# A change to a kernel

A Trainium2 kernel in Tile. Each change is traced through the code before it is run; then its result is given, and at the end why.

## The inputs

From the reference program:

~~~python
D_MODEL = 1024
BATCH = 1
SEQ = 256
DEPTH = 2
DEC_BATCH = 8
DEC_SEQ = 4
PAST_LEN = 2048
PAGE_SIZE = 128
HEAD_DIM = 128
DN_HEADS = 4
DN_DK = HEAD_DIM
DN_DV = HEAD_DIM
DN_QKV = 2 * DN_HEADS * DN_DK + DN_HEADS * DN_DV
CONV_W = 4
RET_HEADS = 4
RET_DK = HEAD_DIM
RET_DV = HEAD_DIM
RET_WIDTH = RET_HEADS * RET_DV
ROPE_BASE = 10000.0
ML_HEADS = 4
ML_DK = HEAD_DIM
ML_DV = HEAD_DIM
ML_WIDTH = ML_HEADS * ML_DV
D_FF = 4 * D_MODEL
CHUNK = 64
DEEPNORM_ALPHA = (2 * DEPTH) ** 0.25
DEEPNORM_BETA = (8 * DEPTH) ** -0.25
LN_EPS = 1e-5
RMS_EPS = 1e-6
PROJ_SIZES = (DN_QKV, DN_HEADS * DN_DV, DN_HEADS, DN_HEADS,
              RET_HEADS * RET_DK, RET_HEADS * RET_DK, RET_WIDTH, RET_WIDTH,
              ML_HEADS * ML_DK, ML_HEADS * ML_DK, ML_WIDTH, ML_WIDTH, ML_HEADS, ML_HEADS,
              3 * D_MODEL)
PROJ_WIDTH = sum(PROJ_SIZES)
kernel_name = 'hybrid_deltanet_retention_mlstm_step'
~~~

The reference program's inputs, by name, type and shape:

~~~text
x_prompt: float32 [1, 256, 1024]
x_sample: float32 [8, 4, 1024]
state_dn_conv: float32 [2, 8, 3, 1536]
state_dn_S: float32 [2, 8, 4, 128, 128]
state_ret_R: float32 [2, 8, 4, 128, 128]
state_ml_C: float32 [2, 8, 4, 128, 128]
state_ml_n: float32 [2, 8, 4, 128]
state_ml_m: float32 [2, 8, 4]
w_in: float32 [2, 1024, 9232]
dn_conv_w: float32 [2, 4, 1536]
dn_A_log: float32 [2, 4]
dn_dt_bias: float32 [2, 4]
dn_norm_w: float32 [2, 128]
ml_i_bias: float32 [2, 4]
ml_f_bias: float32 [2, 4]
ml_norm_w: float32 [2, 512]
w_br_a: float32 [2, 512, 1024]
w_br_b: float32 [2, 512, 1024]
w_br_c: float32 [2, 512, 1024]
w_out: float32 [2, 1024, 1024]
ln1_g: float32 [2, 1024]
ln1_b: float32 [2, 1024]
w_ff1: float32 [2, 1024, 4096]
w_ff2: float32 [2, 4096, 1024]
ln2_g: float32 [2, 1024]
ln2_b: float32 [2, 1024]
~~~

## The kernel

This version passes the check below. Parts that the changes do not touch are left out, as marked.

~~~python
from contextlib import nullcontext
import numpy as np
import concourse.bass as bass
import concourse.tile as tile
from concourse import mybir
from concourse._compat import with_exitstack
F32 = mybir.dt.float32
F32R = mybir.dt.float32r
BF16 = mybir.dt.bfloat16
I32 = mybir.dt.int32
AF = mybir.ActivationFunctionType
ALU = mybir.AluOpType
AX = mybir.AxisListType
PSUM = bass.MemoryType.PSUM
DRAM = bass.MemoryType.DRAM
AHEAD_IN = (0, 0, 0, 0, 1, 2, 3, 4, 5)
AHEAD_FF = (0, 0, 0, 0, 0, 0, 0, 0, 5)
GROUP = 3
FILL_C = (3, 3, 2, 3)
FILL_T = (12, 8, 8)
FILL_M = (4, 4, 4)
FILL_Q = (72, 8, 8, 2)
FILL_X = (8, 11, 10, 9, 8, 8, 10, 10, 9)
P = 128
D = 1024
T = 288
TP = 256
NB = 8
NS = 4
H = 4
L = 2
DFF = 4096
ALPHA = (2 * L) ** 0.25
LN_EPS = 1e-5
RMS_EPS = 1e-6
PAST = 2048
BIG = 1e30
SEG = {}
# ... lines 39 to 44 left out
CVW = 315
SB0 = 259
CONST = {}
_W = 0
# ... lines 49 to 54 left out
CONST_W = _W
def host_consts():
    c = np.zeros((P, CONST_W), np.float32)
    def put(n, a):
        o, s = CONST[n]
        c[:, o:o + s] = a
# ... lines 61 to 63 left out
    pos = np.concatenate([np.arange(TP), np.tile(PAST + np.arange(NS), NB)]).astype(np.float32)
# ... lines 65 to 69 left out
    ks = float(P) ** -0.5
# ... lines 71 to 117 left out
    for i, (hi, lo) in enumerate((((0, 2), (1,)), ((0, 1), (2,)))):
# ... lines 119 to 139 left out
    eye16 = np.tile(np.eye(16, dtype=np.float32).reshape(1, 256), (72, 1))
    return c, m.reshape(P, -1), sel, lgam, np.eye(P, dtype=np.float32), eye16
CHUNKS = ("dq", "dk", "dv", "z", "rq", "rk", "rv", "rg", "mq", "mk", "mv", "mo", "g")
# ... lines 143 to 147 left out
VECS = {}
_V = 0
# ... lines 150 to 153 left out
VEC_W = _V
def tiles_of(w, kt, cw):
    l, k, n = w.shape
    w = w.reshape(l, k // (kt * P), kt, P, n // cw, cw)
    return np.ascontiguousarray(w.transpose(0, 1, 4, 3, 2, 5)).reshape(l, k // (kt * P), n // cw, P, kt * cw)
# ... lines 159 to 166 left out
    gw = np.concatenate([w[:, :, SEG[n]:SEG[n] + 4] for n in ("beta", "mf", "decay", "mi")]
                        + [np.zeros((L, D, 16), np.float32)], axis=2)
# ... lines 169 to 177 left out
        st = i[n].reshape(L, 4, 8, P, P).transpose(0, 1, 3, 2, 4)
# ... lines 179 to 182 left out
    def put(n, a):
        o, s = VECS[n]
        v[:, :, o:o + s] = a
# ... lines 186 to 199 left out
    c, m, sel, _, eye, eye16 = host_consts()
    d.update({"c_f32": c, "c_msk": m, "c_sel": sel, "c_id": eye, "c_eye": eye16})
    return d
OUTS = (("y", (P, 8 * T)), ("o_conv", (L, P, 12 * 27)), ("p_S", (L, P, 512)), ("p_R", (L, P, 512)),
# ... lines 204 to 211 left out
    ps = [asc(r[k].reshape(L, P, H, P).transpose(0, 2, 1, 3)).reshape(L, 1, H, P, P) for k in ("p_S", "p_R", "p_C")]
# ... lines 213 to 220 left out
def tile_trunk(ctx, tc, a):
    nc = tc.nc
    GAM4 = host_consts()[3]
    V, S, G, PE, SP = nc.vector, nc.scalar, nc.gpsimd, nc.tensor, nc.sync
    def pool(name, bufs, **k):
        return ctx.enter_context(tc.tile_pool(name=name, bufs=bufs, **k))
# ... lines 227 to 237 left out
    def nm(s):
        cnt[0] += 1
        return f"{s}_{cnt[0]}"
    def B(name, dt=F32):
        return bp.tile([P, 1260], dt, tag="B", name=nm(name))
    def u9(tl):
        return tl[:, :1152].rearrange("p (u s) -> p u s", s=P)
    def h4(tl):
        return tl[:, :1152].rearrange("p (h t) -> p h t", t=T)
    def HT(name, dt=F32):
        return hp.tile([P, 512], dt, tag="H", name=nm(name))
    def R(name, dt=F32):
        return rp.tile([P, T], dt, tag="R", name=nm(name))
    def PX(name):
        return pmx.tile([P, 512], F32, tag="px", name=nm(name))
    def PM(name):
        return pmm.tile([P, 512], F32, tag="pm", name=nm(name))
    def K(name, *shape, dt=F32, bufs=None):
        kw = {} if bufs is None else {"bufs": bufs}
        return kp.tile([P] + list(shape), dt, tag=name, name=nm(name), **kw)
    XF = xp.tile([P, 8, T], F32, tag="XF", name=nm("XF"))
    XH = xp.tile([P, 8, T + 2], F32R, tag="XH", name=nm("XH"))
    XL = xp.tile([P, 8, T + 2], F32R, tag="XL", name=nm("XL"))
    ones = cp.tile([P, P], F32, name="ones")
    V.memset(ones, 1.0 / 128.0)
    QM = [cp.tile([P, H, T], F32, name=f"QM{i}") for i in range(2)]
    for m_ in QM:
        G.memset(m_, 0.0)
    RB = cp.tile([P, T], F32R, name="RB")
    V.memset(RB.bitcast(F32), 0.0)
    vec = cp.tile([P, L, VEC_W], F32, name="vec")
    ident = cp.tile([P, P], F32, name="ident")
    cst = cp.tile([P, CONST_W], F32, name="cst")
    msk = cp.tile([P, 7, P], BF16, name="msk")
    selr = cp.tile([P, 8], F32, name="selr")
    sel = cp.tile([P, 8], F32R, name="sel")
    def C(n):
        o, s_ = CONST[n]
        return cst[:, o:o + s_]
    def VEC(l, n_, i, n=1):
        o = VECS[n_][0] + i
        return vec[:, l, o:o + n]
    def split(dst_h, dst_l, src, scale=None):
        if scale is None:
            S.copy(dst_h, src)
            V.tensor_tensor(dst_l, src, dst_h.bitcast(F32), op=ALU.subtract)
        else:
            S.activation(dst_h, src, AF.Copy, scale=scale)
            V.scalar_tensor_tensor(dst_l, src, scale, dst_h.bitcast(F32), op0=ALU.mult, op1=ALU.subtract)
    class Stream:
        def __init__(self, blocks, KT):
            self.blocks, self.KT, self.after = list(blocks), KT, None
            self.ready = []
        def get(self, where="W", parts=1):
            if not self.ready:
                KT = self.KT
                sw = 1024 // KT
                r = wp.tile([P, KT, sw], F32, tag="wr", name=nm("wr"))
                blk = self.blocks.pop(0).rearrange("p (k c) -> p k c", k=KT)
                ks = [slice(i * KT // parts, (i + 1) * KT // parts) for i in range(parts)]
                for k in ks:
                    SP.dma_start(r[:, k, :], blk[:, k, :])
                if where == "W":
                    hi = wp.tile([P, KT, sw], F32R, tag="wh", name=nm("wh"), bufs=3)
                    lo = wp.tile([P, KT, sw], F32R, tag="wl", name=nm("wl"), bufs=3)
                else:
                    hi, lo = (B(n_, F32R)[:, :1024].rearrange("p (k c) -> p k c", k=KT) for n_ in ("bh", "bl"))
                for k in ks:
                    S.copy(hi[:, k, :], r[:, k, :])
                    with nullcontext() if self.after is None else tc.issue_after(self.after):
                        V.tensor_tensor(lo[:, k, :], r[:, k, :], hi[:, k, :].bitcast(F32), op=ALU.subtract)
                self.ready = [(hi[:, :, q:q + P], lo[:, :, q:q + P]) for q in range(0, sw, P)]
            return self.ready.pop(0)
    def mm3(ps, hi, lo, xh, xl, start=True, stop=True):
        KT = len(xh)
        for k in range(KT):
            PE.matmul(ps, hi[:, k, :], xh[k], start=start and k == 0, stop=False)
            PE.matmul(ps, hi[:, k, :], xl[k], start=False, stop=False)
            PE.matmul(ps, lo[:, k, :], xh[k], start=False, stop=stop and k == KT - 1)
    def mm3_group(pss, tiles, xh, xl, ks=range(8)):
        for k in ks:
            for ps, (hi, lo) in zip(pss, tiles):
                PE.matmul(ps, hi[:, k, :], xh[k], start=k == 0, stop=False)
                PE.matmul(ps, hi[:, k, :], xl[k], start=False, stop=False)
                PE.matmul(ps, lo[:, k, :], xh[k], start=False, stop=k == 7)
    def rsqrt(out, x, shape):
        f = (lambda n_: K(f"{n_}{shape[0]}", *shape))
        y, t_ = f("rsy"), f("rst")
        V.tensor_scalar(y.bitcast(I32), x.bitcast(I32), 1, None, op0=ALU.logical_shift_right)
        V.tensor_scalar(y.bitcast(I32), y.bitcast(I32), -1, 0x5F1FFFF9, op0=ALU.mult, op1=ALU.add)
        V.tensor_tensor(t_, y, y, op=ALU.mult)
        V.tensor_tensor(t_, t_, x, op=ALU.mult)
        V.tensor_scalar(t_, t_, -0.703952253, 0.703952253 * 2.38924456, op0=ALU.mult, op1=ALU.add)
        V.tensor_tensor(y, y, t_, op=ALU.mult)
        V.tensor_tensor(t_, y, y, op=ALU.mult)
        V.tensor_tensor(t_, t_, x, op=ALU.mult)
        u_ = f("rsu")
        V.tensor_scalar(u_, t_, 0.375, -1.25, op0=ALU.mult, op1=ALU.add)
        V.tensor_tensor(u_, u_, t_, op=ALU.mult)
        V.scalar_tensor_tensor(out, u_, 1.875, y, op0=ALU.add, op1=ALU.mult)
    def bc(col, n):
        return col.unsqueeze(2).to_broadcast([col.shape[0], col.shape[1], n])
    def bcm(m, n):
        return m.unsqueeze(1).to_broadcast([P, n, m.shape[1]])
    GRP = ((0, 4), (4, 8), (8, 9))
    def transpose9(src_p, src_s, evac):
        for g, (u0, u1) in enumerate(GRP):
            ps = PX("tp")
            for u in range(u0, u1):
                src = src_p(u // 4, u % 4) if u < 8 else src_s
                PE.transpose(ps[:, (u - u0) * P:(u - u0 + 1) * P], src, ident)
            evac(u0, u1, ps[:, :(u1 - u0) * P].rearrange("p (u s) -> p u s", s=P))
    ps = PX("warm")
    for _ in range(14):
        PE.matmul(ps[:, :T], RB[:, :P], RB, start=True, stop=True)
    first_st, dv_st = (Stream([a["w_in"][0, CH0[n_] + i] for i in range(4)], 8) for n_ in ("dk", "dv"))
    for q in range(4):
# ... lines 355 to 357 left out
        if q == 0:
            tiles0 = [first_st.get("B", 2)]
    def in_stream(l, seg, n):
        return Stream([a["w_in"][l, CH0[seg] + i] for i in range(n)], 8)
    def gate_weights(l):
        gw = R("gw")[:, :TP].rearrange("p (k c) -> p k c", k=8)
        SP.dma_start(gw.rearrange("p k c -> p (k c)"), a["w_gate"][l])
        return gw
    def prefetch_in(l):
        sk, sv = in_stream(l, "dk", 4), in_stream(l, "dv", 4)
        got, gw = [], []
        def at(f):
            if f == 2:
                gw.append(gate_weights(l))
            n = AHEAD_IN[f]
            while len(got) < n:
                got.append((sk if len(got) < 4 else sv).get("B"))
            return got[:GROUP], (got[GROUP:], sv, gw[0] if gw else None)
        return at
    tiles0 += [first_st.get("B", 2), first_st.get("B", 2)]
    first = [], None
    SP.dma_start(vec.rearrange("p l v -> p (l v)"), a["vec"])
    for hi, lo in tiles0:
        ps = PM("pj")
        mm3(ps[:, :T], hi, lo, [XH[:, k, :T] for k in range(8)], [XL[:, k, :T] for k in range(8)])
        first[0].append(ps[:, :T])
    first = first[0], ([first_st.get("B"), dv_st.get("B")], dv_st, gate_weights(0))
    for l in range(L):
        xh = [XH[:, k, :T] for k in range(8)]
        xl = [XL[:, k, :T] for k in range(8)]
        later = []
        def tick(n=1):
            while later and n:
                later.pop(0)()
                n -= 1
        def proj(seg, fn, st=None, done=(), n=4):
            st = in_stream(l, seg, n) if st is None else st
            for j in range(n):
                if j < len(done):
                    fn(j, done[j])
                    continue
                hi, lo = st.get()
                ps = PM("pj")
                mm3(ps[:, :T], hi, lo, xh, xl)
                fn(j, ps[:, :T])
                tick()
        class Filler:
            def __init__(self, seg, ev):
                self.st, self.ev, self.j, self.k = in_stream(l, seg, 4), ev, 0, 0
                self.done = self.then = None
# ... lines 408 to 430 left out
        def paced(fill, ms, f):
            if not ms:
                return f()
            with tc.issue_after(pe_last[0].ins):
                ins = fill(0, ms)
            with tc.issue_after(ins.ins) if ins is not None else nullcontext():
                return f()
        pe_last = [None]
        tiles, st_dv, gw = first[1]
        tiles = tiles + [st_dv.get()]
# ... lines 441 to 447 left out
        pss = [PX("pj2") for _ in tiles]
        mm3_group([p_[:, :T] for p_ in pss], tiles, xh, xl)
        pss = [p_[:, :T] for p_ in pss]
        def silu_gate(seg, fill=False):
            ZG = h4(B("ZG"))
            def ev(j, ps):
                S.activation(ZG[:, j, :], ps, AF.Tanh, scale=0.5)
                V.scalar_tensor_tensor(ZG[:, j, :], ZG[:, j, :], 1.0, ps, op0=ALU.add, op1=ALU.mult)
            if fill:
                return ZG, Filler(seg, ev)
            proj(seg, ev)
            return ZG
        def tproj(seg, scale=None, fill=False):
            X_ = h4(B(seg))
            def ev(j, ps):
                if scale is None:
                    S.copy(X_[:, j, :], ps)
                else:
                    S.activation(X_[:, j, :], ps, AF.Copy, scale=scale)
            if fill:
                return X_, Filler(seg, ev)
            proj(seg, ev)
            return X_
        def sample_of(X_, name):
            s_ = K(name, H, 32, bufs=1)
            V.tensor_copy(s_, X_[:, :, TP:T])
            return s_.rearrange("p h t -> p (h t)")
        def rotary(X_):
            Y_ = h4(B("rot"))
            SP.dma_start(Y_[0:64], X_[64:128])
            SP.dma_start(Y_[64:128], X_[0:64])
            V.tensor_tensor(X_, X_, bcm(C("cos"), 4), op=ALU.mult)
            V.tensor_tensor(Y_, Y_, bcm(C("sin"), 4), op=ALU.mult)
            V.tensor_tensor(X_, X_, Y_, op=ALU.add)
            return X_
# ... lines 483 to 485 left out
        def conv_group(gi, seg, st=None, done=()):
            CV = B("CV")
# ... lines 488 to 492 left out
            def ev(j, ps):
                S.copy(cv[:, j, 3:SB0], ps[:, :TP])
                S.copy(cvs[:, j, :, 3:7], ps[:, TP:T].rearrange("p (b t) -> p b t", t=NS))
# ... lines 496 to 500 left out
            CO = B("CO")
# ... lines 502 to 515 left out
        GT = R("GT")
        ps = PX("gate")
# ... lines 518 to 522 left out
        ps = PX("gate")
# ... lines 524 to 541 left out
        U = R("U")
        V.tensor_scalar(U, GT, C("sgn"), None, op0=ALU.mult)
        E_ = R("E")
# ... lines 545 to 547 left out
        V.tensor_scalar(den, E_, 2.0, None, op0=ALU.add)
        V.reciprocal(den, den)
        V.tensor_tensor(E_, E_, den, op=ALU.mult)
        s2 = den
        V.tensor_tensor(s2, E_, E_, op=ALU.mult)
# ... lines 553 to 556 left out
        V.scalar_tensor_tensor(pl, pl, 1.0, E_, op0=ALU.add, op1=ALU.mult)
        V.tensor_scalar(U, U, 0.0, None, op0=ALU.max)
        V.scalar_tensor_tensor(U, pl, 2.0, U, op0=ALU.mult, op1=ALU.add)
        V.tensor_scalar(U, U, sc, None, op0=ALU.mult)
        CS = R("CS")
        V.tensor_tensor_scan(CS, C("rm"), U, 0.0, op0=ALU.mult, op1=ALU.add)
        Fr, gc = CS[32:36], CS[64:68]
        IT = R("IT")
# ... lines 565 to 576 left out
        LB = R("LB")
        def s84(ap):
            return ap[:, TP:T].rearrange("p (b t) -> p b t", t=NS)
# ... lines 580 to 598 left out
        rk, fill = tproj("rk", fill=True)
        rv, fill.then = tproj("rv", fill=True)
        fill.done = lambda: rotary(rk)
# ... lines 602 to 612 left out
        ps = PX("dec")
        PE.matmul(ps[:, :64], ones, dr.rearrange("p i b h -> p (i b h)"), start=True, stop=True)
        fill(FILL_C[1])
        DEC = K("DEC", 2, 32)
        V.tensor_scalar(DEC.rearrange("p i x -> p (i x)"), ps[:, :64], 128.0, None, op0=ALU.mult)
        COL = K("COL", 8, 9)
        ps = PX("colp")
# ... lines 620 to 627 left out
        ps = PX("cols")
# ... lines 629 to 640 left out
        WX = K("WX", 2, H)
        S.activation(WX, ps[:, 2 * P:3 * P].rearrange("p (y x) -> p y x", x=32)[:, 1:3, 0:H], AF.Exp)
        EC = K("EC", 6, 9)
# ... lines 644 to 649 left out
        V.tensor_scalar(hb, beta, 0.5, None, op0=ALU.mult)
        V.tensor_tensor(be, beta, egc, op=ALU.mult)
# ... lines 652 to 654 left out
        KP, KS = u9(B("KP")), u9(B("KS"))
        def ev_k(u0, u1, ps):
            S.activation(KS[:, u0:u1], ps, AF.Square)
            if u0 < 8:
                V.tensor_tensor(KP[:, u0:u1], ps, bc(egl[:, u0:u1], P), op=ALU.mult)
# ... lines 660 to 668 left out
        V.tensor_tensor(be, be, br2, op=ALU.mult)
        V.tensor_tensor(br2, br2, beta, op=ALU.mult)
        def kt(u):
            return cs_ if u == 8 else co[:, u % 4, (u // 4) * P:(u // 4 + 1) * P]
# ... lines 673 to 679 left out
        QS = u9(B("QS"))
# ... lines 681 to 686 left out
        def mm4(name, lhs, rhs, u0=0, u1=4):
            ps = PX(name)
            for u in range(u0, u1):
                pe_last[0] = PE.matmul(ps[:, (u - u0) * P:(u - u0 + 1) * P], lhs(u), rhs(u), start=True, stop=True)
            return ps[:, :(u1 - u0) * P].rearrange("p (u s) -> p u s", s=P)
        def rowmask(base, m, c, fresh_mask=True):
            ps = PX("rm")
            if m is not None:
                PE.matmul(ps, msk[:, 0, :], bcm(msk[:, m, :], 4), start=True, stop=False)
            for h in range(H):
                PE.matmul(ps[:, h * P:(h + 1) * P], sel[:, base + h:base + h + 1].to_broadcast([P, P]),
                          RB[:, c * P:(c + 1) * P], start=m is None and h == 0, stop=h == 3)
            return ps.rearrange("p (h t) -> p h t", t=P)
        def rowmask_s(base, m):
            ps = PX("rms")
            PE.matmul(ps[:, :P], msk[:, 0, :], msk[:, m, :], start=True, stop=False)
            for h in range(H):
                PE.matmul(ps[:, 32 * h:32 * h + 32], sel[:, base + h:base + h + 1].to_broadcast([P, P]),
                          RB[:, TP:T], start=False, stop=h == 3)
            return ps[:, :P]
# ... lines 707 to 718 left out
        ps = rowmask_s(0, 4)
        S.activation(E2[:, 8], ps, AF.Exp, bias=ngc[:, 8:9])
        ps = rowmask_s(0, 5)
        S.activation(E1[:, 8], ps, AF.Exp, bias=gcol[:, 8:9], scale=-1.0)
        MM = E1
# ... lines 724 to 735 left out
        ps = PX("KQs")
        PE.matmul(ps[:, :P], cs_, cs_q, start=True, stop=True)
        V.tensor_tensor(E2[:, 8], E2[:, 8], ps[:, :P], op=ALU.mult)
        PT = E2
        md = dp.tile([P, 9, P], F32, tag=f"md{l}", name=f"md{l}")
        qd = dp.tile([8, 16, 9, 16], F32, tag=f"qd{l}", name=f"qd{l}")
        SP.dma_start(md, MM)
        MC = R("MC")[:, :256].rearrange("p (i j) -> p i j", j=16)
        XC = R("XC")[:, :256].rearrange("p (i j) -> p i j", j=16)
# ... lines 745 to 747 left out
        TC = R("TC")
        for j in range(15):
            n = 15 - j
            tv = TC[:72, :n * (j + 1)].rearrange("p (i j) -> p i j", j=j + 1)
            V.tensor_tensor(tv, MC[:72, j + 1:16, j:j + 1].to_broadcast([72, n, j + 1]),
                            XC[:72, j:j + 1, 0:j + 1].to_broadcast([72, n, j + 1]), op=ALU.mult)
            V.tensor_tensor(XC[:72, j + 1:16, 0:j + 1], XC[:72, j + 1:16, 0:j + 1], tv, op=ALU.subtract)
        for b in range(8):
            SP.dma_start(qd[b].rearrange("i u j -> u i j"), XC[9 * b:9 * b + 9])
        qc = R("qc")[:, :144].rearrange("p (u j) -> p u j", j=16)
        SP.dma_start(qc, qd.rearrange("b i u j -> (b i) u j"))
        def qmask(qs_ap, i):
            m_ = QM[i]
            V.tensor_copy(m_.rearrange("p h (b w) -> p h b w", w=36)[:, :, :, 0:NS],
                          qs_ap.rearrange("p (h b t) -> p h b t", h=H, b=NB))
            return m_
        def load_state(name, q, w=P):
            t_ = B("S")[:, :8 * w]
            SP.dma_start(t_, a[name][l, q])
            return t_.rearrange("p (i v) -> p i v", v=w)
        def cross(ps, qm, st, q, w=P):
            for i in range(8):
                b, h = 2 * q + i // 4, i % 4
                PE.matmul(ps[32 * h:32 * h + 32, :w], qm[:, h, 32 * b:32 * b + 32], st[:, i, :],
                          start=b == 0, stop=b == NB - 1, tile_position=(0, 32 * h))
# ... lines 773 to 791 left out
        def kexp(src):
            return stack(src, 0).rearrange("p (h k) -> p h k", h=H)
        def vexp(src, w):
            v_ = stack(src, 1, w).rearrange("p (h v) -> p h v", h=H)
            m_ = B("vx", F32R)[:, :1024].rearrange("p (h b v) -> p h b v", h=H, b=2)
            for b_ in range(2):
                S.activation(m_[:, :, b_, :], v_.bitcast(F32), AF.Copy, scale=C("stk")[:, 4 + b_:5 + b_])
            return m_
# ... lines 800 to 821 left out
        def finish(OT, sig, gate, w, bi, u0, u1):
            n = u1 - u0
            O_ = OT[:, u0:u1]
            OB = OBs[bi] = gate
            ss = K(f"fss{n}", n)
            sq = u9(B("sq"))[:, :n] if n > 1 else K("sq1", 1, P)
            S.activation(sq, O_, AF.Square)
            V.tensor_reduce(ss, sq, axis=AX.X, op=ALU.add)
            if sig is not None:
                V.tensor_tensor(ss, ss, sig[:, u0:u1], op=ALU.mult)
                V.tensor_tensor(ss, ss, sig[:, u0:u1], op=ALU.mult)
            V.tensor_scalar(ss, ss, 1.0 / P, RMS_EPS, op0=ALU.mult, op1=ALU.add)
            r_ = K(f"fr{n}", n)
            rsqrt(r_, ss, [n])
            if sig is not None:
                V.tensor_tensor(r_, r_, sig[:, u0:u1], op=ALU.mult)
            V.tensor_scalar(r_, r_, 0.5, None, op0=ALU.mult)
            V.tensor_tensor(O_, O_, bc(r_, P), op=ALU.mult)
            def rest():
                for c in ((0, 1) if n > 1 else (2,)):
                    ps = PX("tp")
                    if c < 2:
                        for h in range(H):
                            PE.transpose(ps[:, h * P:(h + 1) * P], OT[:, 4 * c + h], ident)
                        sl = slice(c * P, (c + 1) * P)
                        p_ = ps.rearrange("p (h t) -> p h t", t=P)
                    else:
                        PE.transpose(ps[:, :P], OT[:, 8], ident)
                        sl = slice(TP, T)
                        p_ = ps[:, :P].rearrange("p (h t) -> p h t", t=32)
                    if w is not None:
                        V.scalar_tensor_tensor(OB[:, :, sl], p_, w, gate[:, :, sl], op0=ALU.mult, op1=ALU.mult)
                    else:
                        V.tensor_tensor(OB[:, :, sl], p_, gate[:, :, sl], op=ALU.mult)
            return rest
# ... lines 857 to 859 left out
        RK = u9(B("RK"))
        transpose9(lambda c, h: rk[:, h, c * P:(c + 1) * P], rks,
                   lambda u0, u1, ps: V.tensor_tensor(RK[:, u0:u1], ps, bc(C("kdec")[:, u0:u1], P), op=ALU.mult))
        def blocks3(kt, ks, qt, qs, evac):
            for i, (s_, t_) in enumerate(((0, 0), (1, 1), (0, 1))):
                evac(i, mm4("sc", lambda u: kt[:, u, s_ * P:(s_ + 1) * P], lambda u: qt[:, u, t_ * P:(t_ + 1) * P]))
            ps = PX("scs")
            PE.matmul(ps[:, :P], ks, qs, start=True, stop=True)
            evac(3, ps[:, :P].unsqueeze(1))
        RP = [HT("RP").rearrange("p (u s) -> p u s", s=P) for _ in range(3)] + [K("RPs", 1, P)]
# ... lines 870 to 872 left out
        RV = u9(B("RV"))
# ... lines 874 to 876 left out
        OR = u9(B("OR"))
        ps = mm4("o0", lambda u: RP[0][:, u], lambda u: RV[:, u])
        S.copy(OR[:, 0:4], ps)
        ps = PX("o1")
        for h in range(H):
            PE.matmul(ps[:, h * P:(h + 1) * P], RP[2][:, h], RV[:, h], start=True, stop=False)
            PE.matmul(ps[:, h * P:(h + 1) * P], RP[1][:, h], RV[:, 4 + h], start=False, stop=True)
        S.copy(OR[:, 4:8], ps.rearrange("p (u s) -> p u s", s=P))
        ps = PX("R2")
        for h in range(H):
            for c in range(2):
                PE.matmul(ps[:, h * P:(h + 1) * P], RK[:, 4 * c + h], RV[:, 4 * c + h], start=c == 0, stop=c == 1)
        ro = HT("ro").rearrange("p (u s) -> p u s", s=P)
        S.copy(ro, ps.rearrange("p (u s) -> p u s", s=P))
        G.dma_start(a["p_R"][l], ro.rearrange("p h v -> p (h v)"))
        gg, fill = silu_gate("rg", True)
        fill(8)
        ps = PX("rcr")
        for q in range(4):
            st = load_state("state_ret_R", q)
            cross(ps, qm, st, q)
            later.append(lambda st=st, q=q, kx=kx, vx=vx: update(st, q, kx, vx, GAM4, a["s_R"]))
        t2 = K("smp", P, bufs=3)
        S.activation(t2, ps[:, :P], AF.Copy, scale=C("qdec"))
        ps = PX("ros")
        PE.matmul(ps[:, :P], RP[3][:, 0], RV[:, 8], start=True, stop=True)
        V.tensor_tensor(OR[:, 8], t2, ps[:, :P], op=ALU.add)
        fill(32)
        zg, fill = silu_gate("z", True)
        zfill = fill
        mq, fill.then = tproj("mq", fill=True)
        fin_rp = finish(OR, None, gg, None, 1, 0, 8)
        fill(0, FILL_Q[0])
        fin_rp()
        fin_r = finish(OR, None, gg, None, 1, 8, 9)
        QL = u9(B("QL"))
        V.tensor_tensor(QL.rearrange("p u (k j) -> p u k j", j=16), qc.unsqueeze(2).to_broadcast([P, 9, 8, 16]),
                        C("cm16").rearrange("p (k j) -> p k j", j=16).unsqueeze(1).to_broadcast([P, 9, 8, 16]),
                        op=ALU.mult)
        Q16 = u9(B("Q16"))
        V.transpose(Q16, QL)
        E32 = B("E32")[:, :1024].rearrange("p (u s) -> p u s", s=P)
        V.tensor_tensor(E32, MM[:, :8], bcm(C("m32"), 8), op=ALU.mult)
        E128 = MM
        V.tensor_tensor(E128[:, :8], MM[:, :8], bcm(C("m128"), 8), op=ALU.mult)
        Wt = E32
        for c in range(2):
            u0, u1 = 4 * c, 4 * c + 4
            ps = mm4("W", lambda u: E32[:, u], lambda u: Q16[:, u], u0, u1)
            S.copy(Wt[:, u0:u1], ps)
            ps = paced(fill, FILL_Q[1 + c], lambda: mm4("Q32", lambda u: QL[:, u], lambda u: Wt[:, u], u0, u1))
            V.tensor_tensor(Q16[:, u0:u1], Q16[:, u0:u1], ps, op=ALU.subtract)
        NT = E32
        for c in range(2):
            u0, u1 = 4 * c, 4 * c + 4
            ps = paced(fill, 0 if c else FILL_Q[3],
                       lambda: mm4("NT", lambda u: E128[:, u], lambda u: Q16[:, u], u0, u1))
            S.copy(NT[:, u0:u1], ps)
        def solve(c, R0):
# ... lines 936 to 940 left out
            X = V0
            for it in range(3):
# ... lines 943 to 946 left out
                X = Xn
            return X
        fin_r()
        OT = u9(B("OT"))
        X0 = solve(0, R9[:, 0:4])
        ps = paced(fill, FILL_X[3], lambda: mm4("S1", lambda u: KP[:, u], lambda u: X0[:, u]))
        S1 = HT("S1").rearrange("p (u s) -> p u s", s=P)
        S.copy(S1, ps)
        ps = mm4("O0", lambda u: PT[:, u], lambda u: X0[:, u])
        S.copy(OT[:, 0:4], ps)
        ps = mm4("kS", lambda u: kt(4 + u), lambda u: S1[:, u])
# ... lines 958 to 960 left out
        ps = mm4("qS", lambda u: co_q[:, u, P:TP], lambda u: S1[:, u])
# ... lines 962 to 964 left out
        ps = paced(fill, FILL_X[8], lambda: mm4("O1", lambda u: PT[:, 4 + u], lambda u: X1[:, u]))
        V.tensor_tensor(OT[:, 4:8], qs_, ps, op=ALU.add)
        ps = mm4("S2", lambda u: KP[:, 4 + u], lambda u: X1[:, u])
# ... lines 968 to 983 left out
        MK = u9(B("MK"))
        transpose9(lambda c, h: mk[:, h, c * P:(c + 1) * P], mks,
                   lambda u0, u1, ps: V.tensor_tensor(MK[:, u0:u1], ps, bc(ekw[:, u0:u1], P), op=ALU.mult))
        MP = [HT("MP").rearrange("p (u s) -> p u s", s=P) for _ in range(3)] + [K("MPs", 1, P)]
        for i, (s_, t_, m) in enumerate(((0, 0, 3), (1, 1, 3), (0, 1, None))):
# ... lines 989 to 991 left out
        ps = rowmask_s(4, 6)
# ... lines 993 to 995 left out
        MV = B("MV")[:, :9 * W1].rearrange("p (u s) -> p u s", s=W1)
# ... lines 997 to 999 left out
        OM = u9(B("OM"))
        dn = K("dn", 9)
        def px3(name):
            return PX(name)[:, :3 * W1].rearrange("p (u s) -> p u s", s=W1)
# ... lines 1004 to 1020 left out
        def den_(u0, u1):
            S.activation(dn[:, u0:u1], dn[:, u0:u1], AF.Abs)
            V.tensor_tensor(dn[:, u0:u1], dn[:, u0:u1], emm[:, u0:u1], op=ALU.max)
            V.reciprocal(dn[:, u0:u1], dn[:, u0:u1])
# ... lines 1025 to 1042 left out
        MG = h4(B("mgate"))
        def ev_mo(j, ps):
            S.activation(MG[:, j, :], ps, AF.Tanh, scale=0.5)
            V.tensor_scalar(MG[:, j, :], MG[:, j, :], 1.0, VEC(l, "mln", j), op0=ALU.add, op1=ALU.mult)
        st_mo = in_stream(l, "mo", 4)
        def mo_tile(j):
            hi, lo = st_mo.get()
            ps = PM("pj")
            mm3(ps[:, :T], hi, lo, xh, xl)
            ev_mo(j, ps[:, :T])
        mo_tile(0)
        ps = PX("Xs")
# ... lines 1055 to 1058 left out
        ps = PX("Os")
        PE.matmul(ps[:, :P], PT[:, 8], Xs, start=True, stop=True)
        V.tensor_tensor(OT[:, 8], t2, ps[:, :P], op=ALU.add)
        ps = PX("XsT")
# ... lines 1063 to 1073 left out
        ps = PX("mcr")
# ... lines 1075 to 1080 left out
        ps = PX("mos")
# ... lines 1082 to 1087 left out
        MG_ = [h4(B("mg")) for _ in range(2)]
        for n_, (bi, wn) in enumerate(((1, "w_br_b"), (0, "w_br_a"), (2, "w_br_c"))):
            TG = [h4(B("tg")) for _ in range(2)]
# ... lines 1091 to 1100 left out
            OH, OL = h4(B("OH", F32R)), h4(B("OL", F32R))
# ... lines 1102 to 1114 left out
        MH = [h4(B("mh", F32R)) for _ in range(2)]
        ML_ = [h4(B("ml", F32R)) for _ in range(2)]
        for f in range(8):
            split(MH[f // 4][:, f % 4, :], ML_[f // 4][:, f % 4, :], MG_[f // 4][:, f % 4, :], scale=0.5)
        def layer_norm(tiles, Y4, base0, shift, gname, bname, prefetch):
# ... lines 1120 to 1125 left out
            for f, ps in enumerate(tiles):
# ... lines 1127 to 1129 left out
                if f == 0:
                    base0(y, ps)
                    pc = PX("pc")
                    PE.matmul(pc[:, :T], ones, y, start=True, stop=True)
                    ins = S.copy(Cb, pc[:, :T])
                    bases = shift(Cb, ins.ins)
                    V.tensor_tensor(y, y, Cb, op=ALU.subtract)
                    V.tensor_copy(sd, y)
                    S.activation(sq_, y, AF.Square)
                    with tc.issue_after(ins.ins):
                        if gname == "ln1_g":
                            S.preload_act_table_set("natural_log_exp_and_others")
                    if not last:
                        nXH = xp.tile([P, 8, T + 2], F32R, tag="XH", name=nm("XH"))
                        nXL = xp.tile([P, 8, T + 2], F32R, tag="XL", name=nm("XL"))
                        gb = VEC(l, gname, 0, 16).rearrange("p (n f) -> p f n", n=2)
                        split(nXH[:, :, T:], nXL[:, :, T:], gb)
                else:
                    V.tensor_tensor(y, bases[f], ps, op=ALU.add)
                    t_ = R("sqt")
                    S.activation(t_, y, AF.Square)
                    if f < 7 or not last:
                        V.tensor_tensor(sd, sd, y, op=ALU.add)
                        V.tensor_tensor(sq_, sq_, t_, op=ALU.add)
                if f == 6:
                    p1, p2 = PX("p1"), PX("p2")
                    if last:
                        PE.matmul(p1[:, :T], ones, sd, start=True, stop=False)
                        PE.matmul(p2[:, :T], ones, sq_, start=True, stop=False)
                if not last:
                    split(nXH[:, f, :T], nXL[:, f, :T], y, scale=VEC(l, gname, f))
            if not last:
                nxt, nxt2 = nxt(8)
                pss = [(PM if i < 3 else PX)("g1") for i in range(len(nxt))]
                p_t = [p_[:, :T + 2] for p_ in pss]
                xh, xl = ([X_[:, k, :] for k in range(8)] for X_ in (nXH, nXL))
                mm3_group(p_t, nxt, xh, xl, range(1))
            if last:
                PE.matmul(p1[:, :T], ones, Ys[7], start=False, stop=True)
                PE.matmul(p2[:, :T], ones, t_, start=False, stop=True)
            else:
                PE.matmul(p1[:, :T], ones, sd, start=True, stop=True)
                PE.matmul(p2[:, :T], ones, sq_, start=True, stop=True)
            if not last:
                mm3_group(p_t, nxt, xh, xl, range(1, 8))
            mean, var, msq = sd, sq_, Cb
            S.activation(msq, p1[:, :T], AF.Square, scale=0.125)
            V.tensor_scalar(mean, p1[:, :T], 0.125, None, op0=ALU.mult)
            V.scalar_tensor_tensor(var, p2[:, :T], 0.125, msq, op0=ALU.mult, op1=ALU.subtract)
            V.tensor_scalar(var, var, 0.0, LN_EPS, op0=ALU.max, op1=ALU.add)
            r0, rstd = msq, R("rstd")
            S.activation(r0, var, AF.Ln)
            S.activation(r0, r0, AF.Exp, scale=-0.5)
            V.scalar_tensor_tensor(rstd, r0, -0.5, var, op0=ALU.mult, op1=ALU.mult)
            V.tensor_tensor(rstd, rstd, r0, op=ALU.mult)
            ins = V.scalar_tensor_tensor(rstd, rstd, 1.5, r0, op0=ALU.add, op1=ALU.mult)
            for y4 in Y4:
                V.tensor_tensor(y4, y4, bcm(mean, 4), op=ALU.subtract)
            nXF = xp.tile([P, 8, T], F32, tag="XF", name=nm("XF"))
            for f in range(8):
                y = Ys[f]
                V.tensor_tensor(y, y, rstd, op=ALU.mult)
                if not last:
                    S.activation(nXH[:, f, :T], y, AF.Identity, bias=VEC(l, bname, f), scale=VEC(l, gname, f))
                if f in ((0, 2, 4, 6) if last else (3, 5, 7)):
                    S.activation(nXF[:, f, :], y, AF.Identity, bias=VEC(l, bname, f), scale=VEC(l, gname, f))
                else:
                    V.tensor_scalar(nXF[:, f, :], y, VEC(l, gname, f), VEC(l, bname, f), op0=ALU.mult, op1=ALU.add)
                if not last:
                    V.tensor_tensor(nXL[:, f, :T], nXF[:, f, :], nXH[:, f, :T].bitcast(F32), op=ALU.subtract)
                else:
                    SP.dma_start(a["y"][:, f * T:(f + 1) * T], nXF[:, f, :])
            XF, XH, XL = nXF, nXH, nXL
            if last:
                return (None, None, None)
            vals = []
            for p_ in pss:
                wgb = K("wgb", 2, bufs=3)
                V.tensor_copy(wgb, p_[:, T:T + 2])
                u_ = R("u")
                V.scalar_tensor_tensor(u_, mean, wgb[:, 0:1], p_[:, :T], op0=ALU.mult, op1=ALU.subtract)
                V.tensor_tensor(u_, u_, rstd, op=ALU.mult)
                S.activation(u_, u_, AF.Identity, bias=wgb[:, 1:2], scale=-1.0)
                vals.append(u_)
            return vals, nxt2, ins.ins
        def out_tiles():
            mh = [MH[k // 4][:, k % 4, :] for k in range(8)]
            ml = [ML_[k // 4][:, k % 4, :] for k in range(8)]
            st = Stream([a["w_out"][l, i] for i in range(8)], 8)
            two = [st.get(), st.get()]
            pss = [PM("wo"), PM("wo")]
            mm3_group([p_[:, :T] for p_ in pss], two, mh, ml)
            for j in range(8):
                if j < 2:
                    ps = pss[j]
                else:
                    hi, lo = st.get()
                    ps = PM("wo")
                    mm3(ps[:, :T], hi, lo, mh, ml)
                yield ps[:, :T]
        def base_x(y, ps):
            V.scalar_tensor_tensor(y, XF[:, 0, :], ALPHA, ps, op0=ALU.mult, op1=ALU.add)
        def shift_x(Cb, ins):
            for f0, f1 in ((1, 3), (3, 5), (5, 8)):
                V.scalar_tensor_tensor(XF[:, f0:f1, :], XF[:, f0:f1, :], ALPHA, bcm(Cb, f1 - f0), op0=ALU.mult,
                                       op1=ALU.subtract)
            return [XF[:, f, :] for f in range(8)]
        def prefetch_ff():
            st = Stream([a["w_ff1"][l, i] for i in range(16)], 8)
            got = []
            def at(f):
                n = AHEAD_FF[f]
                while len(got) < n:
                    got.append(st.get("B"))
                return got[:GROUP], (got[GROUP:], st)
            return at
        YO = [h4(B("yo")) for _ in range(2)]
        pre, (pre2, ff_st), ff_after = layer_norm(out_tiles(), YO, base_x, shift_x, "ln1_g", "ln1_b", prefetch_ff)
        xh = [XH[:, k, :T] for k in range(8)]
        xl = [XL[:, k, :T] for k in range(8)]
        AC = [h4(B("ac")) for _ in range(2)]
        def ff_tiles():
            for half in range(2):
                FH = [h4(B("fh", F32R)) for _ in range(4)]
                FL = [h4(B("fl", F32R)) for _ in range(4)]
                def act(j, ps):
                    r_ = R("relu")
                    S.activation(r_, ps, AF.Relu)
                    V.scalar_tensor_tensor(r_, ps, 0.0, r_, op0=ALU.max, op1=ALU.mult)
                    split(FH[j // 4][:, j % 4, :], FL[j // 4][:, j % 4, :], r_)
                st = ff_st
                j0 = 0
                if half == 0:
                    tiles = pre2 + [st.get()]
                    st.after = ff_after
                    pss = [PX("f1") for _ in tiles]
                    mm3_group([p_[:, :T] for p_ in pss], tiles, xh, xl)
                    for j0, p_ in enumerate(pre + [p_[:, :T] for p_ in pss]):
                        act(j0, p_)
                    j0 += 1
                else:
                    st = Stream([a["w_ff1"][l, 16 + i] for i in range(16)], 8)
                for j in range(j0, 16):
                    if j == 8:
                        st.after = None
                    hi, lo = st.get()
                    ps = PM("f1")
                    mm3(ps[:, :T], hi, lo, xh, xl)
                    act(j, ps[:, :T])
                for f0 in range(0, 8, 2):
                    fs = (f0, f0 + 1)
                    pss = {f: PM("f2") for f in fs}
                    for kg in range(2):
                        for f in fs:
                            hi, lo = Stream([a["w_ff2"][l, 2 * half + kg, f]], 8).get()
                            mm3(pss[f][:, :T], hi, lo, [FH[2 * kg + k // 4][:, k % 4, :] for k in range(8)],
                                [FL[2 * kg + k // 4][:, k % 4, :] for k in range(8)], start=kg == 0, stop=kg == 1)
                            if kg == 0:
                                continue
                            ac = AC[f // 4][:, f % 4, :]
                            if half == 0:
# ... lines 1291 to 1293 left out
        def base_ff(y, ps):
            V.tensor_tensor(y, y, ps, op=ALU.add)
        def shift_ff(Cb, ins):
            for i, f0, f1 in ((0, 1, 4), (1, 0, 4)):
                V.tensor_tensor(AC[i][:, f0:f1, :], AC[i][:, f0:f1, :], bcm(Cb, f1 - f0), op=ALU.subtract)
            return [AC[f // 4][:, f % 4, :] for f in range(8)]
# ... lines 1300 to 1302 left out
def kernel(**inputs):
# ... lines 1304 to 1308 left out
    for n, v in arrays.items():
        a[n[3:]] = nc.dram_tensor(n, v.shape, mybir.dt.from_np(v.dtype), kind="ExternalInput").ap()
    for n, shape in OUTS:
        a[n] = nc.dram_tensor(f"out_{n}", shape, F32, kind="ExternalOutput").ap()
# ... lines 1313 to 1317 left out
~~~

## The check

Each version is built for the chip and then run in the instruction-level simulator with its race detector on. The run must end, and the outputs must be finite and agree with the reference within bounds. A version can fail by a data race, a semaphore race, a deadlock, NaN or inf, wrong values, a read of memory that it has not written, or a refusal by the build. The simulator fills memory that was never written with NaN and refuses most reads of bytes that still belong to an earlier tile. Tile gives a tile its slot at its first write; tiles of one tag take their slots in the order in which the code first writes them, while other ready work may be reordered; a deadlock over slots is found when the kernel is built. The race detector takes semaphore waits and drains, with what follows from them, as order. Queue order serves between TensorE's matmuls and transposes, except in the row-tile case below; on another engine it does not order a compute instruction's write after an earlier compute instruction's read, whatever the distance. It also counts as data races, when nothing orders them, two engines on one PSUM bank and 32-partition quadrant, reads included; two matmuls from different row tiles of one tiling mode into one bank and quadrant; and two Pool instructions in which different Q7 cores both read or both write the same 16 partitions, the cores being counted from each operand's start partition. A wait on an engine's compute instruction covers its earlier compute instructions. Most reads of SBUF or PSUM bytes last written under another tensor's name are refused, padding included.

## Change 1, to the kernel above

~~~diff
--- before.py
+++ after.py
@@ -14,7 +14,7 @@
 PSUM = bass.MemoryType.PSUM
 DRAM = bass.MemoryType.DRAM
 AHEAD_IN = (0, 0, 0, 0, 1, 2, 3, 4, 5)
-AHEAD_FF = (0, 0, 0, 0, 0, 0, 0, 0, 5)
+AHEAD_FF = (0, 0, 0, 0, 0, 1, 2, 3, 5)
 GROUP = 3
 FILL_C = (3, 3, 2, 3)
 FILL_T = (12, 8, 8)
@@ -288,7 +288,7 @@
         def __init__(self, blocks, KT):
             self.blocks, self.KT, self.after = list(blocks), KT, None
             self.ready = []
-        def get(self, where="W", parts=1):
+        def get(self, where="W", parts=1, defer=None):
             if not self.ready:
                 KT = self.KT
                 sw = 1024 // KT
@@ -304,8 +304,12 @@
                     hi, lo = (B(n_, F32R)[:, :1024].rearrange("p (k c) -> p k c", k=KT) for n_ in ("bh", "bl"))
                 for k in ks:
                     S.copy(hi[:, k, :], r[:, k, :])
+                    if defer is not None:
+                        continue
                     with nullcontext() if self.after is None else tc.issue_after(self.after):
                         V.tensor_tensor(lo[:, k, :], r[:, k, :], hi[:, k, :].bitcast(F32), op=ALU.subtract)
+                if defer is not None:
+                    defer.append(lambda: V.tensor_tensor(lo, r, hi.bitcast(F32), op=ALU.subtract))
                 self.ready = [(hi[:, :, q:q + P], lo[:, :, q:q + P]) for q in range(0, sw, P)]
             return self.ready.pop(0)
     def mm3(ps, hi, lo, xh, xl, start=True, stop=True):
@@ -314,12 +318,14 @@
             PE.matmul(ps, hi[:, k, :], xh[k], start=start and k == 0, stop=False)
             PE.matmul(ps, hi[:, k, :], xl[k], start=False, stop=False)
             PE.matmul(ps, lo[:, k, :], xh[k], start=False, stop=stop and k == KT - 1)
-    def mm3_group(pss, tiles, xh, xl, ks=range(8)):
-        for k in ks:
+    def mm3_group(pss, tiles, xh, xl, ks=range(8), lag=0):
+        for k in range(ks[0], ks[-1] + 1 + (lag if ks[-1] == 7 else 0)):
             for ps, (hi, lo) in zip(pss, tiles):
-                PE.matmul(ps, hi[:, k, :], xh[k], start=k == 0, stop=False)
-                PE.matmul(ps, hi[:, k, :], xl[k], start=False, stop=False)
-                PE.matmul(ps, lo[:, k, :], xh[k], start=False, stop=k == 7)
+                if k in ks:
+                    PE.matmul(ps, hi[:, k, :], xh[k], start=k == 0, stop=False)
+                    PE.matmul(ps, hi[:, k, :], xl[k], start=False, stop=False)
+                if k >= lag:
+                    PE.matmul(ps, lo[:, k - lag, :], xh[k - lag], start=False, stop=k - lag == 7)
     def rsqrt(out, x, shape):
         f = (lambda n_: K(f"{n_}{shape[0]}", *shape))
         y, t_ = f("rsy"), f("rst")
@@ -372,7 +378,7 @@
             n = AHEAD_IN[f]
             while len(got) < n:
                 got.append((sk if len(got) < 4 else sv).get("B"))
-            return got[:GROUP], (got[GROUP:], sv, gw[0] if gw else None)
+            return got[:GROUP], lambda: (got[GROUP:], sv, gw[0] if gw else None), ()
         return at
     tiles0 += [first_st.get("B", 2), first_st.get("B", 2)]
     first = [], None
@@ -756,6 +762,10 @@
             SP.dma_start(qd[b].rearrange("i u j -> u i j"), XC[9 * b:9 * b + 9])
         qc = R("qc")[:, :144].rearrange("p (u j) -> p u j", j=16)
         SP.dma_start(qc, qd.rearrange("b i u j -> (b i) u j"))
+        E32 = B("E32")[:, :1024].rearrange("p (u s) -> p u s", s=P)
+        V.tensor_tensor(E32, MM[:, :8], bcm(C("m32"), 8), op=ALU.mult)
+        E128 = MM
+        V.tensor_tensor(E128[:, :8], MM[:, :8], bcm(C("m128"), 8), op=ALU.mult)
         def qmask(qs_ap, i):
             m_ = QM[i]
             V.tensor_copy(m_.rearrange("p h (b w) -> p h b w", w=36)[:, :, :, 0:NS],
@@ -882,6 +892,8 @@
             PE.matmul(ps[:, h * P:(h + 1) * P], RP[2][:, h], RV[:, h], start=True, stop=False)
             PE.matmul(ps[:, h * P:(h + 1) * P], RP[1][:, h], RV[:, 4 + h], start=False, stop=True)
         S.copy(OR[:, 4:8], ps.rearrange("p (u s) -> p u s", s=P))
+        gg, fill = silu_gate("rg", True)
+        fin_rp = finish(OR, None, gg, None, 1, 0, 8)
         ps = PX("R2")
         for h in range(H):
             for c in range(2):
@@ -889,7 +901,6 @@
         ro = HT("ro").rearrange("p (u s) -> p u s", s=P)
         S.copy(ro, ps.rearrange("p (u s) -> p u s", s=P))
         G.dma_start(a["p_R"][l], ro.rearrange("p h v -> p (h v)"))
-        gg, fill = silu_gate("rg", True)
         fill(8)
         ps = PX("rcr")
         for q in range(4):
@@ -905,7 +916,6 @@
         zg, fill = silu_gate("z", True)
         zfill = fill
         mq, fill.then = tproj("mq", fill=True)
-        fin_rp = finish(OR, None, gg, None, 1, 0, 8)
         fill(0, FILL_Q[0])
         fin_rp()
         fin_r = finish(OR, None, gg, None, 1, 8, 9)
@@ -915,10 +925,6 @@
                         op=ALU.mult)
         Q16 = u9(B("Q16"))
         V.transpose(Q16, QL)
-        E32 = B("E32")[:, :1024].rearrange("p (u s) -> p u s", s=P)
-        V.tensor_tensor(E32, MM[:, :8], bcm(C("m32"), 8), op=ALU.mult)
-        E128 = MM
-        V.tensor_tensor(E128[:, :8], MM[:, :8], bcm(C("m128"), 8), op=ALU.mult)
         Wt = E32
         for c in range(2):
             u0, u1 = 4 * c, 4 * c + 4
@@ -1150,7 +1156,7 @@
                     S.activation(t_, y, AF.Square)
                     if f < 7 or not last:
                         V.tensor_tensor(sd, sd, y, op=ALU.add)
-                        V.tensor_tensor(sq_, sq_, t_, op=ALU.add)
+                        added = V.tensor_tensor(sq_, sq_, t_, op=ALU.add)
                 if f == 6:
                     p1, p2 = PX("p1"), PX("p2")
                     if last:
@@ -1159,11 +1165,12 @@
                 if not last:
                     split(nXH[:, f, :T], nXL[:, f, :T], y, scale=VEC(l, gname, f))
             if not last:
-                nxt, nxt2 = nxt(8)
+                nxt, more, low = nxt(8)
                 pss = [(PM if i < 3 else PX)("g1") for i in range(len(nxt))]
                 p_t = [p_[:, :T + 2] for p_ in pss]
                 xh, xl = ([X_[:, k, :] for k in range(8)] for X_ in (nXH, nXL))
-                mm3_group(p_t, nxt, xh, xl, range(1))
+                lag, ahead = (6, 2) if low else (0, 1)
+                mm3_group(p_t, nxt, xh, xl, range(ahead), lag)
             if last:
                 PE.matmul(p1[:, :T], ones, Ys[7], start=False, stop=True)
                 PE.matmul(p2[:, :T], ones, t_, start=False, stop=True)
@@ -1171,27 +1178,33 @@
                 PE.matmul(p1[:, :T], ones, sd, start=True, stop=True)
                 PE.matmul(p2[:, :T], ones, sq_, start=True, stop=True)
             if not last:
-                mm3_group(p_t, nxt, xh, xl, range(1, 8))
+                mm3_group(p_t, nxt, xh, xl, range(ahead, 8), lag)
             mean, var, msq = sd, sq_, Cb
             S.activation(msq, p1[:, :T], AF.Square, scale=0.125)
             V.tensor_scalar(mean, p1[:, :T], 0.125, None, op0=ALU.mult)
             V.scalar_tensor_tensor(var, p2[:, :T], 0.125, msq, op0=ALU.mult, op1=ALU.subtract)
-            V.tensor_scalar(var, var, 0.0, LN_EPS, op0=ALU.max, op1=ALU.add)
+            ins = V.tensor_scalar(var, var, 0.0, LN_EPS, op0=ALU.max, op1=ALU.add)
+            if not last:
+                with tc.issue_after(ins.ins):
+                    for fn in low:
+                        fn()
             r0, rstd = msq, R("rstd")
             S.activation(r0, var, AF.Ln)
             S.activation(r0, r0, AF.Exp, scale=-0.5)
             V.scalar_tensor_tensor(rstd, r0, -0.5, var, op0=ALU.mult, op1=ALU.mult)
             V.tensor_tensor(rstd, rstd, r0, op=ALU.mult)
             ins = V.scalar_tensor_tensor(rstd, rstd, 1.5, r0, op0=ALU.add, op1=ALU.mult)
-            for y4 in Y4:
-                V.tensor_tensor(y4, y4, bcm(mean, 4), op=ALU.subtract)
+            V.tensor_tensor(Y4[0], Y4[0], bcm(mean, 4), op=ALU.subtract)
+            with nullcontext() if last else tc.issue_after(ins.ins):
+                V.tensor_tensor(Y4[1], Y4[1], bcm(mean, 4), op=ALU.subtract)
+                nxt2 = None if last else more()
             nXF = xp.tile([P, 8, T], F32, tag="XF", name=nm("XF"))
             for f in range(8):
                 y = Ys[f]
                 V.tensor_tensor(y, y, rstd, op=ALU.mult)
                 if not last:
                     S.activation(nXH[:, f, :T], y, AF.Identity, bias=VEC(l, bname, f), scale=VEC(l, gname, f))
-                if f in ((0, 2, 4, 6) if last else (3, 5, 7)):
+                if f in ((0, 2, 4, 6) if last else (2, 3, 5, 6, 7)):
                     S.activation(nXF[:, f, :], y, AF.Identity, bias=VEC(l, bname, f), scale=VEC(l, gname, f))
                 else:
                     V.tensor_scalar(nXF[:, f, :], y, VEC(l, gname, f), VEC(l, bname, f), op0=ALU.mult, op1=ALU.add)
@@ -1236,12 +1249,14 @@
             return [XF[:, f, :] for f in range(8)]
         def prefetch_ff():
             st = Stream([a["w_ff1"][l, i] for i in range(16)], 8)
-            got = []
+            got, low = [], []
+            def more():
+                return [st.get("B") for _ in range(AHEAD_FF[8] - GROUP)], st
             def at(f):
-                n = AHEAD_FF[f]
+                n = min(AHEAD_FF[f], GROUP)
                 while len(got) < n:
-                    got.append(st.get("B"))
-                return got[:GROUP], (got[GROUP:], st)
+                    got.append(st.get("B", defer=low if got else None))
+                return got, more, low
             return at
         YO = [h4(B("yo")) for _ in range(2)]
         pre, (pre2, ff_st), ff_after = layer_norm(out_tiles(), YO, base_x, shift_x, "ln1_g", "ln1_b", prefetch_ff)
@@ -1263,7 +1278,7 @@
                     tiles = pre2 + [st.get()]
                     st.after = ff_after
                     pss = [PX("f1") for _ in tiles]
-                    mm3_group([p_[:, :T] for p_ in pss], tiles, xh, xl)
+                    mm3_group([p_[:, :T] for p_ in pss], tiles, xh, xl, lag=2)
                     for j0, p_ in enumerate(pre + [p_[:, :T] for p_ in pss]):
                         act(j0, p_)
                     j0 += 1
~~~

### Trace

1. The hunks, in order.
 - `AHEAD_FF` becomes (0,0,0,0,0,1,2,3,5): the ff1 prefetch starts at f=5 (tags "wr", "B").
 - `get` gains `defer`: the hi copy is traced at once, the `lo` subtraction becomes a closure.
 - `mm3_group` gains `lag`: the lo products trail by `lag` steps.
 - `prefetch_in.at` returns a triple with an empty third part.
 - `E32`/`E128` move up, behind the `qc` load (tag "B", and `MM` in place).
 - `silu_gate("rg", True)` and the first `finish` move above `R2` (tag "B", and tiles of the helper `K`).
 - `layer_norm`: `added` is named; `nxt(8)` gives `nxt, more, low`; `lag, ahead`; the closures run after `var`; one Y4 half and `more()` sit in `issue_after`; f=2 and f=6 move to ScalarE.
 - `prefetch_ff` passes `defer`, with `more` for the rest.
 - The f1 group uses lag=2.

2. Is `mm3_group` still a full product with lag 0? `range(ks[0], ks[-1]+1)` is 0..7 for the default and 0..0 for `range(1)`. Each k gives hi·xh, hi·xl, lo·xh. The stop falls at k=7. `range(1, 8)` gives 1..7. The products are those of the old code.

3. Lag 2 with `range(8)`: the loop is 0..9. Trips 0 and 1 give two hi products each. Trip 5 gives hi 5 and lo 3. Trips 8 and 9 give lo 6 and 7, with the stop at 9-2=7. Start is only at k=0 on the first product of each `ps`. Each group has its own `PX` tile, and two live tiles never share a bank, so no start clears another group's bits. This closes.

4. Lag 6 with ahead 2: the first call has ks 0..1 and `ks[-1]` is 1, so the loop is 0..1. It makes only hi products because `k >= lag` is false. The second call has ks 2..7 and the loop is 2..13. At k=6 the first `lo[:, 0, :]` is read, and at k=13 it reads `lo[:, 7, :]` and stops. The indices stay in 0..7. The arithmetic is right provided `lo` holds data.

5. Which `lo` tiles are deferred? In `prefetch_ff.at`, `while len(got) < n: got.append(st.get("B", defer=low if got else None))`. At n=1 `got` is empty, so defer is None and the first tile's lo is written at once. For n=2 and n=3 `got` is non-empty, so `low` is passed, although at n=2 the list is empty: `defer is not None` is true for `[]`. The KT is 8, so `sw` is 128 and each get takes a fresh block. In `get` the loop does `S.copy(hi...)` then `continue`, and afterwards `defer.append(lambda: V.tensor_tensor(lo, r, hi.bitcast(F32), ...))`. So `low` ends with two closures, and `lo` of tiles 2 and 3 has had no write. The closure locals `lo, r, hi` belong to that call, so there is no late binding across calls.

6. Where are the closures run against the reads? In `layer_norm`, the printed order is:
 - `nxt, more, low = nxt(8)`;
 - `lag, ahead = (6, 2) if low else (0, 1)`, hence (6, 2);
 - `mm3_group(p_t, nxt, xh, xl, range(ahead), lag)`;
 - the `p1`/`p2` matmuls;
 - `mm3_group(p_t, nxt, xh, xl, range(ahead, 8), lag)`;
 - `mean`, `var`;
 - `with tc.issue_after(ins.ins): for fn in low: fn()`.
 The second group traces `PE.matmul(ps, lo[:, k - lag, :], xh[k - lag], ...)` for all three tiles, 8 reads each. The only write of `lo` for tiles 2 and 3 is traced after those reads. Could lag 6 have been meant to cover this? Lag moves the lo matmuls within the call only; the call itself still precedes `fn()`.

7. Does anything turn the order round? Dependencies follow the order in which instructions are traced. The read finds no earlier writer, so no read-after-write edge exists; the later subtraction gets a write-after-read edge instead and comes behind the matmul. `issue_after(ins.ins)` puts the subtraction behind `var` on VectorE, and `var` needs `p2`; it never puts a matmul behind the subtraction. Unprinted lines 1127-1129 stand in the loop over f and 1120-1125 before it, while the closures for f=7 must survive to the printed `for fn in low`; that loop is the printed caller. Even an extra call would not be implied by any printed line. So the 16 reads of tiles 2 and 3 meet bytes of a B slot not written under that name: never written or an older B tile's. This occurs in layer 0's first layer norm on every schedule.

8. Remaining places: `prefetch_in` returns `()` for `low`, so lag 0 and ahead 1 apply, and `more()` returns `got[GROUP:]` of already loaded tiles. `more` is called only when not last. It holds.

9. `E32` and `E128` early: `SP.dma_start(md, MM)` is traced before `V.tensor_tensor(E128[:, :8], MM[:, :8], ...)`, so the in-place write waits for that DMA. Both reads of `MM` come in order, E32 first, and row 8 is untouched. `Wt` still overwrites `E32` after its matmul.

10. `finish` moved: before `rest` it reads only `OR[:, 0:8]`, whose last write `S.copy(OR[:, 4:8], ...)` is just above. The gate is read only in `rest`, run after `fill(0, FILL_Q[0])`. Fine.

11. Slots: two "wr" tiles stay held until the closures. Their subtraction waits for `var`, with one more "wr" needed for out tile 7. The pool's counts are left out, so no deadlock can be shown.

12. Weighing: the read-before-write of the deferred `lo` is certain and is met in layer 0. A build complaint over a slotless tile is a lesser possibility, as is a slot deadlock. The forecast is a refused read of unwritten or foreign bytes.

Verdict before the run: it reads memory that it has not written, or goes out of bounds (chance of passing: 3 in 100).

### Result

The version read memory that it had not written, or went out of bounds.

~~~text
RuntimeError: Attempt to read data for sbuf tensor bl_728_4708 (id: 512) accessed memory that's potentially conflicting with
  - tg_622_3999 (line 242, id: 430)
~~~

## Trying a fix

Step 6 found it: the refused `bl_728_4708` is a deferred `lo`, read where `tg_622_3999` had lain. The closures must be traced before the second `mm3_group`. Moving that call behind them keeps the deferral behind `var`, which needs only `p1` and `p2`, already traced.

~~~diff
--- before.py
+++ after.py
@@ -1178,6 +1178,4 @@
                 PE.matmul(p1[:, :T], ones, sd, start=True, stop=True)
                 PE.matmul(p2[:, :T], ones, sq_, start=True, stop=True)
-            if not last:
-                mm3_group(p_t, nxt, xh, xl, range(ahead, 8), lag)
             mean, var, msq = sd, sq_, Cb
             S.activation(msq, p1[:, :T], AF.Square, scale=0.125)
@@ -1189,4 +1187,5 @@
                     for fn in low:
                         fn()
+                mm3_group(p_t, nxt, xh, xl, range(ahead, 8), lag)
             r0, rstd = msq, R("rstd")
             S.activation(r0, var, AF.Ln)
~~~

Both deferred subtractions now precede every `lo` read in the trace, so each matmul waits for its writer. No cycle arises: `var` waits for the `p2` matmul, which stays ahead of the moved group, and the first group reads no `lo` at lag 6. The order in which tags are first written stays the same. Pool counts are unprinted, so a slot deadlock or a fault hidden behind the refusal remains possible, but less likely. Chance of passing: 86 in 100.

The patched version passed the check.

The pass confirms that the read-before-write is gone, and rules out the slot deadlock that the forecast feared; the patched version was not run on a chip. The patch cures the fault. `defer`, lag 6 and the early prefetch all stay, and nothing of the change is given up: the moved hi products of k=2 to 5 gain no wait on the subtractions, while some later ones are traced behind `lo` reads that now wait for them. The printed lines show no other place to mend, since `more()` passes no `defer`.

## Why change 1 failed

Most reads must find their bytes already written under their own tile's name; the check's section states this. Tile draws a read-after-write edge only from a writer that is traced before the read. Before the change these lines were protected because `get` traced every `lo` subtraction itself.

A chip would be harmed: the code gives the matmuls no wait on the subtraction, so they would multiply leftover bytes. The size of the error was not run.

The trace in hindsight. Steps 5 to 7 decided it. The message settles step 7's alternative in favour of an older B tile's bytes.

Step 11 is probably false in "two "wr" tiles stay held until the closures ... with one more "wr" needed for out tile 7". `enumerate(tiles)` draws out tile 7 before the body of f=7. If the prefetch is called with that f (the call is in left-out lines), `AHEAD_FF[6]` is 2, so one deferred tile is held at that point. The patched version, with the same deferral, settles the deadlock doubt of steps 11 and 12.

Step 9 rested partly on left-out lines for other readers of `MM`.

To carry over. When a change defers a tile's first write into a closure, find where the closure is called and check that this comes before every traced read of the tile. A lag inside the reading helper does not help if the whole helper call is traced first.
